# A change to a kernel

A Trainium2 kernel in raw Bass. Each change is traced through the code before it is run; then its result is given, and at the end why.

## The inputs

From the reference program:

~~~python
D_MODEL = 1024
BATCH = 1
SEQ = 256
DEPTH = 1
DEC_BATCH = 8
DEC_SEQ = 8
PAST_LEN = 2048
PAGE_SIZE = 128
MIX_WIDTH = D_MODEL
LRU_WIDTH = MIX_WIDTH // 2
SGU_WIDTH = MIX_WIDTH - LRU_WIDTH
HEAD_DIM = 64
LRU_HEADS = LRU_WIDTH // HEAD_DIM
SGU_HEADS = SGU_WIDTH // HEAD_DIM
N_OUT_GROUPS = MIX_WIDTH // HEAD_DIM
CHUNK = 128
CONV_WIDTH = 4
LRU_C = 8.0
IN_COLS = 2 * LRU_WIDTH + 2 * SGU_WIDTH
N_EXPERTS = 64
TOP_K = 8
EXPERT_DIM = D_MODEL // 4
SHARED_DIM = D_MODEL // 4
ROUTED_SCALE = 2.5
EPS = 1e-6
kernel_name = 'hymba_style_rglru_sgu_moe_adaln_step'
~~~

The reference program's inputs, by name, type and shape:

~~~text
x_prompt: float32 [1, 256, 1024]
x_sample: float32 [8, 8, 1024]
c_prompt: float32 [1, 1024]
c_sample: float32 [8, 1024]
state_lru_h: float32 [1, 8, 512]
state_conv: float32 [1, 8, 3, 512]
ada_w: float32 [1, 1024, 6144]
ada_b: float32 [1, 6144]
norm_mix_g: float32 [1, 1024]
norm_ffn_g: float32 [1, 1024]
w_in: float32 [1, 1024, 2048]
conv_w: float32 [1, 4, 512]
conv_b: float32 [1, 512]
gate_r_w: float32 [1, 8, 64, 64]
gate_r_b: float32 [1, 512]
gate_i_w: float32 [1, 8, 64, 64]
gate_i_b: float32 [1, 512]
lru_lambda: float32 [1, 512]
sgu_norm_g: float32 [1, 512]
sgu_w: float32 [1, 8, 128, 128]
sgu_b: float32 [1, 8, 128]
out_norm_g: float32 [1, 1024]
w_out: float32 [1, 1024, 1024]
router_w: float32 [1, 1024, 64]
router_bias: float32 [1, 64]
exp_w_gate: float32 [1, 64, 1024, 256]
exp_w_up: float32 [1, 64, 1024, 256]
exp_w_down: float32 [1, 64, 256, 1024]
shared_w_gate: float32 [1, 1024, 256]
shared_w_up: float32 [1, 1024, 256]
shared_w_down: float32 [1, 256, 1024]
final_norm_g: float32 [1024]
~~~

## The kernel

This version passes the check below. Parts that the changes do not touch are left out, as marked.

~~~python
from contextlib import ExitStack
import concourse.bass as bass
from concourse import mybir
F32 = mybir.dt.float32
U32 = mybir.dt.uint32
BF16 = mybir.dt.bfloat16
I32 = mybir.dt.int32
ALU = mybir.AluOpType
ACT = mybir.ActivationFunctionType
AX = mybir.AxisListType.X
P = 128
D = 1024
KT = D // P
NPR = 256
NB, NT = 8, 8
T = NPR + NB * NT
TILES = [(0, 128), (128, 128), (256, 64)]
W = 512
CW = 4
CT = W // P
NE = 64
FE = 256
NSEQ = 9
EPS = 1e-6
HALF = D // 2
OOB = 2 * D
SLOTS = 4
# ... lines 28 to 31 left out
ROUND = 128
ROUNDS = -(-T // ROUND)
SEG = NPR + CW - 1
SS = NT + CW - 1
def build(nc, io):
    with ExitStack() as ctx:
# ... lines 38 to 44 left out
        acc_rows = [nc.dram_tensor(f"acc_rows{b}", [2 * T, HALF], F32).ap() for b in range(2)]
        xn_half = xn_rows.rearrange("t (h n) -> (t h) n", h=2)
        gu = [sb(f"gu{s}", [P, KT, 512]) for s in range(SLOTS)]
# ... lines 48 to 50 left out
        xn = sb("xn", [P, 3, D])
        xT = sb("xT", [P, KT, T])
        mb = sb("mb", [P, 2, 2, D])
        gmod = sb("gmod", [P, 2, D])
        gn = sb("gn", [P, D])
        sh = sb("sh", [P, 3, D])
# ... lines 57 to 77 left out
        dnf = dn[:, :, :].rearrange("p s n -> p (s n)")
# ... lines 79 to 94 left out
        gnf = part(2 * P).rearrange("p (j n) -> p j n", j=2)
# ... lines 96 to 100 left out
        adab = shf[:, 1024:2560].rearrange("p (j n) -> p j n", j=12)
# ... lines 102 to 104 left out
        xnf = xn[:, :, :].rearrange("p t n -> p (t n)")
        us = xnf[:, 0:1536].rearrange("p (t n) -> p t n", t=3)
        vv = xnf[:, 1536:3072].rearrange("p (t n) -> p t n", t=3)
        crow = gmod[0:NSEQ, 0, :]
# ... lines 109 to 139 left out
        prod = mbf[:, 1984:2176].rearrange("p (t e) -> p t e", t=3)
        posk = mbf[:, 2176:2182].rearrange("p (a t) -> p a t", a=2)
        mv = mbf[:, 2304:3072].rearrange("p (a t e c) -> p a t e c", a=2, t=3, c=2)
# ... lines 143 to 155 stand in the diff
        s = {n: sem(n) for n in names}
        ld_piece = [sem(f"ld_piece{i}") for i in range(SLOTS)]
        ld_gu = [sem(f"ld_gu{i}") for i in range(SLOTS)]
        ld_dn = [sem(f"ld_dn{i}") for i in range(SLOTS)]
# ... lines 160 to 163 left out
        acc_back = [sem(f"acc_back{t}") for t in range(3)]
        dve_link, act_link = sem("dve_link"), sem("act_link")
        mix_p = io["ada_w"][0].rearrange("(p k) n -> p k n", k=KT)
        ada_p = io["ada_w"][0].rearrange("(p k) (j n) -> j p k n", k=KT, n=512)
        win_p = io["w_in"][0].rearrange("(k p) (j n) -> j p k n", p=P, n=512)
        wout_p = io["w_out"][0].rearrange("(k p) (j n) -> j p k n", p=P, n=512)
        eg = io["exp_w_gate"][0].rearrange("e (p k) f -> e p (k f)", k=KT)
# ... lines 171 to 177 stand in the diff
        E_NO = NP + 1
        SH_SLOT = SH_NO % SLOTS
        def used(n):
            if n == SH_NO:
                return s["sh_ready"], 3
            kind, j = PIECES[n]
            if kind == "mix":
                return s["mix_used"], j + 1
            if kind == "ada":
                return s["mod_ready"], j - 3
            if kind == "in":
                return s["prj_ready"], prj_no[[("xa", CT - 1), ("ga", CT - 1), ("u", 2), ("v", 2)][j]] + 1
            return s["wout_ready"], 5
        def gslot(u):
            return (E_NO + u) % SLOTS
        def dslot(u):
            return (1 + u) % SLOTS
        TP = {}
        for n in (["c", "gb", "bs"] + [f"x{t}{h}" for t in range(3) for h in range(2)] + ["ch", "w0", "w1", "ws"]
                  + [f"g{c}" for c in range(CT)] + ["s0", "s1", "s2", "y0", "y1", "y2", "hc"]
# ... lines 198 to 201 left out
        PRJ = ([("xa", c) for c in range(CT)] + [("ga", c) for c in range(CT)] + [("r", c) for c in range(CT)]
               + [("i", c) for c in range(CT)] + [("v", t) for t in range(3)] + [("u", t) for t in range(3)])
        prj_no = {n: i for i, n in enumerate(PRJ)}
        def prj_bank(n):
# ... lines 206 to 212 stand in the diff
        vrs = small[:, 9:12]
        s8 = small[:, 12:16]
        lam = chT[:, :, 39]
# ... lines 216 to 219 left out
        def over_e(ap):
            return ap.rearrange("p (t o) -> p t o", o=1).to_broadcast([P, 3, NE])
        block = ctx.enter_context(nc.Block())
        @block.sync
        def _(sync):
            sync.dma_start(crow[0:1, :], io["c_prompt"]).then_inc(s["ld_c"], 16)
            sync.dma_start(crow[1:NSEQ, :], io["c_sample"]).then_inc(s["ld_c"], 16)
# ... lines 227 to 241 stand in the diff
                if n >= SLOTS:
# ... lines 243 to 251 stand in the diff
                               io[name][0].rearrange("(p k) f -> p k f", k=KT)).then_inc(ld_shared_gu, 16)
            def load_gu(r, i, u):
                g = r * NE + i * U + u
                if isinstance(g, int) and g < SLOTS:
                    sync.wait_ge(*used(E_NO + g - SLOTS))
                else:
                    sync.wait_ge(s["gu_done"], g - (SLOTS - 1))
# ... lines 259 to 261 left out
            def load_dn(r, i, u):
                g = r * NE + i * U + u
                if isinstance(g, int) and g == SLOTS - 1:
                    sync.wait_ge(s["sh_down_ready"], 5)
                elif not (isinstance(g, int) and g < SLOTS):
                    sync.wait_ge(s["y_ready"], g - (SLOTS - 1))
# ... lines 268 to 272 left out
            sync.wait_ge(s["ya_done"], CT)
            sync.wait_ge(s["mix_free"], 1)
            sync.dma_start(dn[:, 0, :], io["shared_w_down"][0].rearrange("(p j) n -> p (j n)", j=2)).then_inc(ld_shared_dn, 16)
# ... lines 276 to 285 left out
                for u in range(U):
                    load_gu(0, i, u)
                    load_dn(0, *back(i, u))
# ... lines 289 to 295 stand in the diff
                        if u:
                            load_dn(r, 0, u - 1)
                    with sync.Fori(1, NE // U) as i:
                        for u in range(U):
# ... lines 300 to 308 stand in the diff
                t0, n = TILES[t]
                sync.wait_ge(s["out_done"], turn + 1)
                dst = io["y_prompt"][0, t0:t0 + n, :] if t < 2 else io["y_sample"].rearrange("b t n -> (b t) n")
                sync.dma_start(dst, xn[0:n, t, :]).then_inc(s["fin_step"], 16)
            sync.wait_ge(s["fin_step"], 48)
            sync.wait_ge(s["out_small"], 64)
            sync.wait_ge(s["v_out"], 16)
        @block.gpsimd
        def _(pool):
            pool.memset(ident[:, :], 0.0).then_inc(s["consts"], 1)
            pool.memset(ones[:, :], 1.0).then_inc(s["consts"], 1)
            pool.memset(upper[:, :], 1.0).then_inc(s["consts"], 1)
            pool.wait_ge(s["consts"], 3)
            pool.affine_select(out=ident[:, :], in_=ident[:, :], compare_op=ALU.not_equal, fill=1.0, base=0,
                               pattern=[[-1, P]], channel_multiplier=1).then_inc(s["consts"], 1)
            pool.affine_select(out=upper[:, :], in_=upper[:, :], compare_op=ALU.is_gt, fill=0.0, base=0,
                               pattern=[[1, P]], channel_multiplier=-1).then_inc(s["consts"], 1)
            pool.iota(tokc[:, :], allow_small_or_imprecise_dtypes=True, pattern=[[2 * P, 3]], base=-OOB, channel_multiplier=2).then_inc(s["consts"], 1)
            def put_mods(m0, m1, done):
                for g in range(4):
                    pool.dma_start(mod_rows[:, m0 * D:m1 * D].rearrange("q (j g n) -> q j g n", g=4, n=P)[:, :, g, :],
                                   mods[32 * g:32 * g + NSEQ, 2 * m0:2 * m1, :]).then_inc(s[done], 16)
            def get_mods(m, full, samples, done):
                pool.dma_start(full, mod_rows[0:1, m * D:(m + 1) * D].to_broadcast([P, D])).then_inc(s[done], 16)
                pool.dma_start(samples, mod_rows[1:NSEQ, m * D:(m + 1) * D].rearrange("q (o n) -> q o n", o=1).to_broadcast([NB, NT, D])).then_inc(s[done], 16)
            pool.wait_ge(s["blk_zero"], 3)
# ... lines 335 to 340 stand in the diff
            pool.wait_ge(s["ld_wsn"], 16 * NB)
            pool.affine_select(out=wsn[0:64, :, :], in_=wsn[0:64, :, :], compare_op=ALU.is_ge, fill=0.0, base=0,
# ... lines 343 to 346 left out
            get_mods(2, gmod[:, 0, :], gmod[0:64, 1, :], "gm_in")
# ... lines 348 to 353 left out
            pool.dma_start(io["v_sample"].rearrange("o b t n -> (o b t) n"), vv[0:64, 2, :]).then_inc(s["v_out"], 16)
# ... lines 355 to 357 left out
            pool.dma_start(io["h_prompt"].rearrange("o b n -> (o b) n"), hrow[0:1, :]).then_inc(s["out_small"], 16)
            pool.dma_start(io["h_sample"].rearrange("o b n -> (o b) n"), hrow[1:9, :]).then_inc(s["out_small"], 16)
            pool.dma_start(io["conv_prompt"].rearrange("o b j n -> (o b j) n"), hrow[9:12, :]).then_inc(s["out_small"], 16)
            pool.dma_start(io["conv_sample"].rearrange("o b j n -> (o b j) n"), hrow[12:36, :]).then_inc(s["out_small"], 16)
            pool.wait_ge(s["mix_free"], 1)
            pool.memset(et[:, 0:2048], 0.0).then_inc(s["xg_zero"], 1)
            for t, (t0, n) in enumerate(TILES):
                pool.wait_ge(s["xn_ready"], t + 1)
                pool.dma_start(xn_rows[t0:t0 + n, :], xn[0:n, t, :]).then_inc(s["tok_written"], 16)
            pool.wait_ge(s["gf_wrote"], 64)
            get_mods(5, gmod[:, 0, :], gmod[0:64, 1, :], "gf_in")
            pool.iota(iota_s[:, 0:P], allow_small_or_imprecise_dtypes=True, pattern=[[1, P]], base=0, channel_multiplier=0).then_inc(s["iota_in"], 1)
# ... lines 370 to 377 left out
            def is_full(r, i, u):
                return pool.value_load(cnt_i[0:1, bass.ds(i * U + u, 1)], min_val=0, max_val=T) > (r * ROUND + 64)
# ... lines 380 to 395 left out
            def scatter(r, i, u):
# ... lines 397 to 402 left out
                pool.indirect_dma_start(acc_rows[u % 2], bass.IndirectOffsetOnAxis(ap=idx[:, u, 0:1], axis=0),
# ... lines 404 to 407 left out
                with pool.If(full):
                    pool.indirect_dma_start(acc_rows[u % 2], bass.IndirectOffsetOnAxis(ap=idx[:, u, 1:2], axis=0),
# ... lines 410 to 419 left out
            def rounds(r):
                moving(r)
                if r == 0:
                    pool.wait_ge(s["flags"], 1)
                    pool.wait_ge(s["tok_written"], 48)
                    pool.wait_ge(s["xg_zero"], 1)
                    pool.wait_ge(s["acc_zeroed"], 32)
                for u in range(AHEAD):
                    gather(r, 0, u)
                body(r, 0, first=True)
                with pool.Fori(1, NE // U - 1) as i:
# ... lines 431 to 451 stand in the diff
            def link(ins):
                nl[0] += 1
                ins.then_inc(act_link, 1)
                act.wait_ge(act_link, nl[0])
            rows = [(0, io["state_conv"][0].rearrange("b j n -> (b j) n")), (24, io["state_lru_h"][0]), (32, io["conv_w"][0]),
                    (36, io["conv_b"]), (37, io["gate_r_b"]), (38, io["gate_i_b"]), (39, io["lru_lambda"]),
                    (40, io["out_norm_g"][:, 0:W])]
            for r0, src in rows:
                act.dma_start(chrow[r0:r0 + src.shape[0], :], src).then_inc(s["ld_ch"], 16)
            act.wait_ge(s["ld_c"], 32)
            act.activation(crow, crow, ACT.Silu).then_inc(s["csilu"], 1)
            act.dma_start(gbrow[0:8], io["norm_mix_g"][0].rearrange("(k p) -> k p", p=P)).then_inc(s["ld_gb"], 16)
            act.dma_start(gbrow[8:16], io["sgu_b"][0]).then_inc(s["ld_gb"], 16)
            act.wait_ge(s["adab_zero"], 1)
            for j in range(4):
                act.dma_start(adam[32 * j:32 * j + NSEQ], io["ada_b"][:, 512 * j:512 * (j + 1)].to_broadcast([NSEQ, 512])).then_inc(s["ld_adam"], 16)
            act.wait_ge(s["blk_zero"], 3)
            for wt, name in ((wr, "gate_r_w"), (wi, "gate_i_w")):
# ... lines 470 to 481 stand in the diff
                act.activation(xn[0:n, t, :], x[0:n, t, :], ACT.Square, accum_out=ssq[0:n, t:t + 1]).then_inc(s["sumsq"], 1)
            act.wait_ge(s["rs_in"], 4)
            act.activation(rstd, rstd, ACT.Sqrt).then_inc(s["rstd_ready"], 1)
            act.wait_ge(s["rstd_ready"], 1)
            act.activation(xn[:, 1, :], x[:, 1, :], ACT.Copy, scale=rstd[:, 1:2]).then_inc(s["xn_done"], 1)
            def xT_back(name, t):
                t0, n = TILES[t]
                for h in range(2):
                    act.wait_ge(s["tp_ready"], TP[f"{name}{t}{h}"] + 1)
                    act.activation(xT[:, 4 * h:4 * h + 4, t0:t0 + n],
# ... lines 492 to 500 left out
            def prj(kind, n):
                act.wait_ge(s["prj_ready"], prj_no[(kind, n)] + 1)
                return prj_bank((kind, n))
            act.wait_ge(s["conv_step"], 1)
            for c in range(CT):
                b = prj("xa", c)
                link(act.activation(xap[:, c, CW - 1:SEG], b[:, 0:NPR], ACT.Copy))
                act.activation(xap[:, c, SEG:].rearrange("p (b j) -> p b j", b=NB)[:, :, CW - 1:],
# ... lines 509 to 515 stand in the diff
                act.activation(ii[:, c, :], prj("i", c)[:, 0:T], ACT.Sigmoid, bias=chT[:, c, 38:39]).then_inc(s["prj_evac"], 1)
            act.wait_ge(s["prj_evac"], prj_no[("i", CT - 1)] + 1)
            act.wait_ge(s["softp"], 15)
            for c in range(CT):
                act.activation(aa[:, c, :], rr[:, c, :], ACT.Exp, scale=s8[:, c:c + 1]).then_inc(s["expd"], 1)
            act.wait_ge(s["expd"], CT)
            for c in range(CT):
# ... lines 523 to 526 left out
            def gelu(kind, dst):
                for t, (t0, n) in enumerate(TILES):
                    b = prj(kind, t)
# ... lines 530 to 536 left out
            for t, (t0, n) in enumerate(TILES):
                act.wait_ge(s["prj_evac"], prj_no[("v", t)] + 1)
# ... lines 539 to 545 left out
            for t, (t0, n) in enumerate(TILES):
                act.wait_ge(s["yb_step"], 7 * t + 6)
                act.activation(small[0:n, 16:24], small[0:n, 16:24], ACT.Sqrt).then_inc(s["yb_sqrt"], 1)
            for t, (t0, n) in enumerate(TILES):
                act.wait_ge(s["tp_ready"], TP[f"y{t}"] + 1)
                act.activation(xT[:, 4:8, t0:t0 + n], tp_bank(f"y{t}")[:, :].rearrange("p (k n) -> p k n", k=4)[:, :, 0:n],
                               ACT.Copy).then_inc(s["tp_evac"], 1)
            for t, (t0, n) in enumerate(TILES):
# ... lines 554 to 580 left out
            def shared_out(t):
                n = TILES[t][1]
                for c in range(2):
                    act.wait_ge(s["sh_down_ready"], min(2 * t + c, 4) + 1)
                    b = bank[5 + c][:, :] if t < 2 else bank[5][64 * c:64 * c + 64, :]
                    act.activation(sh[0:n, t, c * HALF:(c + 1) * HALF], b, ACT.Copy).then_inc(s["sh_evac"], 1)
# ... lines 587 to 618 left out
            def rounds(r):
                spread_table(r)
                if r == 0:
                    shared_act(2)
                    act.wait_ge(s["out_small"], 64)
                    for t in range(3):
                        shared_out(t)
                xt1(r, 0, 0)
                body(r, 0, first=True)
                with act.Fori(1, NE // U - 1) as i:
                    body(r, i)
                body(r, NE // U - 1, last=True)
# ... lines 631 to 646 stand in the diff
        @block.tensor
        def _(pe):
            def tp_wait(n):
# ... lines 650 to 652 left out
            def piece(kind, j):
                n = piece_no[(kind, j)]
                pe.wait_ge(ld_piece[n % SLOTS], 16 * (n // SLOTS + 1))
                return gu[n % SLOTS]
            def ada(j):
                w = piece("ada", j)
# ... lines 659 to 665 left out
            def prj_wait(kind, n):
                no = prj_no[(kind, n)]
                if no >= 4:
                    pe.wait_ge(s["prj_evac"], no - 3)
# ... lines 670 to 685 stand in the diff
                    if t < 2:
                        mm = pe.matmul(b[:, 0:width], xT[:, k, t0:t0 + n], w[:, k, :], start=(k == 0), stop=(k == KT - 1))
                    else:
                        for c in range(2):
                            mm = pe.matmul(b[64 * c:64 * c + 64, 0:width // 2], xT[:, k, t0:t0 + n],
                                           w[:, k, c * width // 2:(c + 1) * width // 2], start=(k == 0), stop=(k == KT - 1))
                return mm
            def tokens(kind, j):
                w = piece("in", j)
                for t in range(3):
                    tile_product(prj_wait(kind, t), t, w, W).then_inc(s["prj_ready"], 1)
            pe.wait_ge(s["consts"], 6)
            pe.wait_ge(s["csilu"], 1)
            pe.wait_ge(s["consts_v"], 5)
            b = tp_wait("c")
            for k in range(KT):
                mm = pe.transpose(b[:, 32 * k:32 * k + NSEQ], crow[:, k::KT], ident[0:NSEQ, 0:NSEQ])
            mm.then_inc(s["tp_ready"], 1)
            pe.wait_ge(s["ld_gb"], 32)
            pe.wait_ge(s["sel_in"], 1)
# ... lines 706 to 708 left out
            def turn(name, done, t):
                t0, n = TILES[t]
# ... lines 711 to 714 left out
                for h in range(2):
                    b = tp_wait(f"{name}{t}{h}")
                    for k in range(4):
                        mm = pe.transpose(b[:, k * P:k * P + n], xn[0:n, t, (4 * h + k) * P:(4 * h + k + 1) * P], ident[0:n, 0:n])
                    mm.then_inc(s["tp_ready"], 1)
            def mix(n):
                w = piece("mix", n).rearrange("p k n -> p (k n)")
                for k in range(2):
                    for j in range(4):
                        mm = pe.matmul(bank[0][32 * j:32 * j + 32, :], cT[:, 2 * n + k, :],
                                       w[:, k * 2 * D + j * 512:k * 2 * D + (j + 1) * 512], start=(n == 0 and k == 0), stop=(n == 3 and k == 1))
                mm.then_inc(s["mix_used"], 1)
# ... lines 727 to 739 left out
            channels("xa", 0)
            pe.wait_ge(s["ld_ch"], 16 * 8)
            b = tp_wait("ch")
            for c in range(CT):
                mm = pe.transpose(b[:, 41 * c:41 * c + 41], chrow[0:41, c * P:(c + 1) * P], ident[0:41, 0:41])
            mm.then_inc(s["tp_ready"], 1)
            ada(4)
            ada(5)
            channels("ga", 1)
            ada(6)
            pe.wait_ge(s["ld_rg"], 64)
            pe.wait_ge(s["conv_done"], 1)
            for kind, wt in (("r", wr), ("i", wi)):
                if kind == "i":
                    ada(7)
                for c in range(CT):
                    pe.matmul(prj_wait(kind, c)[:, 0:T], wt[:, c, :], xc[:, c, :], start=True, stop=True).then_inc(s["prj_ready"], 1)
# ... lines 757 to 762 left out
            b = tp_wait("ws")
# ... lines 764 to 766 left out
            tokens("v", 3)
            ada(8)
            ada(9)
# ... lines 770 to 778 stand in the diff
                for g in range(8):
                    w = wT[:, g, :] if t < 2 else wsT[0:64, g, :]
                    mm = pe.matmul(b[0:n, g * 64:(g + 1) * 64], w, vv[0:n, t, g * 64:(g + 1) * 64], start=True, stop=True)
# ... lines 782 to 785 left out
            pe.wait_ge(s["ya_done"], CT)
            def wout(t, ks):
                t0, n = TILES[t]
                for c in range(2):
                    b = bank[WO_BANK[2 * t + c]] if t < 2 else bank[WO_BANK[4]]
                    if t < 2:
                        for k in ks:
                            mm = pe.matmul(b[:, :], xT[:, k, t0:t0 + n], w[c][:, k, :], start=(k == 0), stop=(k == KT - 1))
                        if ks[-1] == KT - 1:
                            mm.then_inc(s["wout_ready"], 1)
                if t == 2:
                    for k in ks:
                        for c in range(2):
                            mm = pe.matmul(b[64 * c:64 * c + 64, :], xT[:, k, t0:t0 + n], w[c][:, k, :], start=(k == 0), stop=(k == KT - 1))
                    if ks[-1] == KT - 1:
# ... lines 801 to 825 left out
            def shared_gu(t):
                tile_product(bank[4 + t], t, gu[SH_SLOT], 2 * FE).then_inc(s["sh_ready"], 1)
            def logits(t):
                t0, n = TILES[t]
# ... lines 830 to 838 left out
            tile_product(bank[4], 0, gu[SH_SLOT], 2 * FE, range(4, KT)).then_inc(s["sh_ready"], 1)
# ... lines 840 to 857 left out
            tile_product(bank[5], 1, gu[SH_SLOT], 2 * FE, range(5, KT)).then_inc(s["sh_ready"], 1)
# ... lines 859 to 889 left out
            def gate_up(r, i, u, full):
                e = r * NE + i * U + u
                pe.wait_ge(ld_gu[gslot(u)], 8 * (e - u % SLOTS) + 32)
# ... lines 893 to 920 left out
            def down(r, i, u, full):
                e = r * NE + i * U + u
                pe.wait_ge(ld_dn[dslot(u)], 4 * (e - u % SLOTS) + 16)
                pe.wait_ge(s["ht_evac"], e + 1)
                if isinstance(e, int) and e == 0:
                    pe.wait_ge(s["sh_evac"], 6)
# ... lines 927 to 955 left out
            def shared_down(t):
                t0, n = TILES[t]
# ... lines 958 to 962 left out
                mm.then_inc(s["h_ready"], 1)
# ... lines 964 to 967 left out
                else:
                    pe.wait_ge(s["sh_evac"], 2 * t)
                pe.wait_ge(s["h_evac"], t + 1)
                def product(c, j):
                    dst = bank[5 + c][:, :] if t < 2 else bank[5][64 * c:64 * c + 64, :]
                    return pe.matmul(dst, shT[:, j, 0:n], dn[:, 0, j * D + c * HALF:j * D + (c + 1) * HALF],
                                     start=(j == 0), stop=(j == 1))
                if t < 2:
                    for c in range(2):
                        product(c, 0)
                        product(c, 1).then_inc(s["sh_down_ready"], 1)
                else:
# ... lines 980 to 982 left out
                    mm.then_inc(s["sh_down_ready"], 1)
            def rounds(r):
                if r == 0:
                    shared_gu(2)
                table(r)
                if r == 0:
                    for t in range(3):
                        shared_down(t)
                    pe.wait_ge(s["flags"], 1)
                turn_x(r, 0, 0, is_full(r, 0, 0))
                body(r, 0, first=True)
                with pe.Fori(1, NE // U - 1) as i:
                    body(r, i)
                before = body(r, NE // U - 1, last=True)
                turn_h(r, NE // U - 1, U - 1, before)
# ... lines 998 to 1006 stand in the diff
            def link(ins):
                nl[0] += 1
# ... lines 1009 to 1013 left out
            dve.memset(cT[:, :, :], 0.0).then_inc(s["cT_zero"], 1)
            dve.memset(adam, 0.0).then_inc(s["adab_zero"], 1)
            dve.memset(wr, 0.0).then_inc(s["blk_zero"], 1)
            dve.memset(wi, 0.0).then_inc(s["blk_zero"], 1)
            dve.memset(wsn[0:64], 0.0).then_inc(s["blk_zero"], 1)
            dve.memset(gnf, 0.0).then_inc(s["gnf_zero"], 1)
            dve.memset(adab[:, 4:12, :], 0.0).then_inc(s["gnf_zero"], 1)
# ... lines 1021 to 1023 left out
            dve.memset(halfc[0:64, :], float(OOB)).then_inc(s["consts_v"], 1)
            dve.memset(halfc[64:P, :], float(OOB + 1)).then_inc(s["consts_v"], 1)
            dve.memset(blk[:, :], 0.0).then_inc(s["consts_v"], 1)
            dve.wait_ge(s["consts_v"], 3)
            dve.memset(blk[0:64, 0:64], 1.0 / 64).then_inc(s["consts_v"], 1)
            dve.memset(blk[64:P, 64:P], 1.0 / 64).then_inc(s["consts_v"], 1)
            dve.wait_ge(s["cT_zero"], 1)
            dve.wait_ge(s["consts"], 6)
            dve.tensor_copy(sel.rearrange("p (b t) -> p b t", b=NB), ident[0:8, 0:8].rearrange("p (o t) -> p o t", o=1).to_broadcast([8, NB, NT]))\
                .then_inc(s["sel_in"], 1)
# ... lines 1034 to 1040 stand in the diff
                dve.tensor_scalar(rstd[0:n, t:t + 1], ssq[0:n, t:t + 1], 1.0 / D, EPS, ALU.mult, ALU.add).then_inc(s["rs_in"], 1)
            dve.wait_ge(s["rs_in"], 3)
            dve.memset(rstd[64:P, 2:3], 1.0).then_inc(dve_link, 1)
# ... lines 1044 to 1046 left out
            def mod(j):
                dve.wait_ge(s["mod_ready"], j - 3)
                dve.tensor_tensor(mods[:, j, :], bank[j % 2][:, 0:P], adab[:, j, :], ALU.add).then_inc(s["mod_evac"], 1)
            dve.wait_ge(s["rstd_ready"], 1)
            for t in (0, 2):
                n = TILES[t][1]
                dve.tensor_scalar(xn[0:n, t, :], x[0:n, t, :], rstd[0:n, t:t + 1], None, ALU.mult).then_inc(s["xn_done"], 1)
            dve.wait_ge(s["ld_adam"], 64)
            dve.wait_ge(s["mix_used"], 4)
# ... lines 1056 to 1058 left out
            for j in range(2):
                dve.scalar_tensor_tensor(mixA[:, 4 * j:4 * j + 4, :], modT[:, 1, j, :, 0:NSEQ], 1.0,
                                         gnT[:, 4 * j:4 * j + 4].rearrange("p (k o) -> p k o", o=1).to_broadcast([P, 4, NSEQ]),
                                         ALU.add, ALU.mult).then_inc(s["mix_coef"], 1)
                dve.tensor_copy(mixB[:, 4 * j:4 * j + 4, :], modT[:, 0, j, :, 0:NSEQ]).then_inc(s["mix_coef"], 1)
# ... lines 1064 to 1066 left out
            def over_t(ap):
                return ap[:, :, 1:NSEQ].rearrange("p k (b o) -> p k b o", o=1).to_broadcast([P, KT, NB, NT])
# ... lines 1069 to 1073 left out
            def normed(t, done, work):
# ... lines 1075 to 1077 left out
                dve.tensor_tensor(xn[0:n, t, :].rearrange("t (k p) -> t p k", k=KT), work[0:n, :].rearrange("t (p k) -> t p k", k=KT),
# ... lines 1079 to 1081 left out
            dve.tensor_copy(chT[:, :, :], tp_get("ch")[:, 0:41 * CT].rearrange("p (c r) -> p c r", c=CT)).then_inc(s["tp_evac"], 1)
# ... lines 1083 to 1099 left out
            link(dve.scalar_tensor_tensor(sp[5], sp[5], 1.0, sp[3], ALU.add, ALU.mult))
            soft(dve.tensor_scalar(sp[0], sp[0], 0.0, -8.0, ALU.max, ALU.mult))
            soft(dve.tensor_scalar(sp[5], sp[5], -16.0, None, ALU.mult))
# ... lines 1103 to 1109 stand in the diff
            xcs = xc[:, :, NPR:].rearrange("p c (b j) -> p c b j", b=NB)
            for k in range(CW):
                for c in range(CT):
# ... lines 1113 to 1119 left out
                dve.wait_ge(s["conv_step"], 2 + 2 * CT * (k + 1))
            link(dve.tensor_copy(hc[:, :, 9:12], xap[:, :, SEG - 3:SEG]))
            dve.tensor_copy(hc[:, :, 12:36].rearrange("p c (b j) -> p c b j", b=NB), xas[:, :, :, NT:SS]).then_inc(s["conv_done"], 1)
            dve.wait_ge(s["ld_adab"], 64)
# ... lines 1124 to 1127 left out
            dve.tensor_copy(wsT[0:64], tp_get("ws")[0:64, :].rearrange("p (g q) -> p g q", g=8)).then_inc(s["tp_evac"], 1)
            dve.wait_ge(s["expd"], CT)
            dve.tensor_tensor(dd, aa, aa, ALU.mult).then_inc(s["lru_asq"], 1)
            dve.wait_ge(s["expd"], 2 * CT)
            link(dve.tensor_tensor(ii, ii, xc, ALU.mult))
            dve.wait_ge(s["lru_asq"], 1)
# ... lines 1134 to 1149 left out
            dve.wait_ge(s["prj_evac"], 2 * CT)
# ... lines 1151 to 1156 left out
            dve.wait_ge(s["ld_gnf"], 64)
            dve.scalar_tensor_tensor(mods[:, 8:10, :], mods[:, 8:10, :], 1.0, gnf, ALU.add, ALU.mult).then_inc(s["fm_scaled"], 1)
            dve.wait_ge(s["gv_sq"], 3)
            for t, (t0, n) in enumerate(TILES):
# ... lines 1161 to 1164 left out
            for c in range(CT):
                dve.tensor_scalar(dd[:, c, :], tp_get(f"g{c}")[:, 0:T], EPS, None, ALU.add).then_inc(s["tp_evac"], 1)
            dve.wait_ge(s["v_sqrt"], 1)
            dve.wait_ge(s["ld_rows"], 32)
            for t, (t0, n) in enumerate(TILES):
                dve.scalar_tensor_tensor(vv[0:n, t, :], vv[0:n, t, :], vrs[0:n, t:t + 1], vg_row[0:n, :], ALU.mult, ALU.mult).then_inc(s["v_done"], 1)
            dve.wait_ge(s["tp_evac"], TP[f"g{CT - 1}"] + 1)
            for c in range(4):
                dve.reciprocal(dd[:, c, :], dd[:, c, :]).then_inc(s["gms_eps"], 1)
            dve.memset(spare, 0.0).then_inc(s["gms_eps"], 1)
            dve.wait_ge(s["gms_sqrt"], 1)
# ... lines 1176 to 1181 stand in the diff
                def v3(ap):
                    return ap.rearrange("p (g d) -> p g d", g=8)
                sq = wnat[0:n, 0:4, :].rearrange("p g q -> p (g q)")
                bs = (bsT if t < 2 else bsS)[0:n, :].rearrange("p (g o) -> p g o", o=1).to_broadcast([n, 8, 64])
# ... lines 1186 to 1189 left out
                dve.wait_ge(s["prj_evac"], prj_no[("u", t)] + 1)
# ... lines 1191 to 1205 left out
                dve.tensor_tensor(v3(uu), v3(uu), gs.rearrange("p (g o) -> p g o", o=1).to_broadcast([n, 8, 64]), ALU.mult).then_inc(s["yb_step"], 1)
# ... lines 1207 to 1209 left out
            work = et[:, 4096 + HALF:4096 + HALF + D]
            def residual(t):
                n = TILES[t][1]
                for c in range(2):
# ... lines 1214 to 1219 left out
                    wk = work[0:n, c * HALF:(c + 1) * HALF]
# ... lines 1221 to 1223 left out
                    else:
                        dve.tensor_tensor(x[0:n, t, HALF:D], x[0:n, t, HALF:D], wk, ALU.add).then_inc(s["x2_done"], 1)
            def norm2(t):
                n = TILES[t][1]
                dve.wait_ge(s["x2_sq"], t + 1)
                dve.tensor_scalar(rstd[0:n, t:t + 1], ssq[0:n, t:t + 1], 1.0 / D, EPS, ALU.mult, ALU.add).then_inc(s["rs2_in"], 1)
# ... lines 1230 to 1232 left out
                if t == 0:
                    dve.wait_ge(s["v_out"], 16)
# ... lines 1235 to 1282 left out
            def shared_hidden(t):
# ... lines 1284 to 1287 left out
                if t:
                    dve.wait_ge(s["h_ready"], t)
                dve.tensor_tensor(shid[0:n, :].rearrange("t (j p) -> t p j", j=2), sgs[0:n, :].rearrange("t (p j) -> t p j", j=2),
                                  (bank[4 + t][0:n, FE:2 * FE] if t < 2 else up_s).rearrange("t (p j) -> t p j", j=2), ALU.mult).then_inc(s["sh_hid"], 1)
            def shared_turned(t):
                n = TILES[t][1]
                dve.wait_ge(s["h_ready"], t + 1)
                if t:
                    dve.wait_ge(s["sh_down_ready"], 2 * t)
# ... lines 1297 to 1349 left out
            def rounds(r):
                if r == 0:
                    dve.wait_ge(s["iota_in"], 1)
                for k in range(TOP):
                    one_hot(r, k)
                    if r == 0 and k == 1:
                        counts()
                    if r == 0 and k == 3:
                        shared_hidden(0)
                for u in range(AHEAD + 1):
                    index(r, 0, u)
                if r == 0:
                    for t in range(3):
                        shared_turned(t)
                        if t < 2:
                            shared_hidden(t + 1)
                xt0(r, 0, 0)
                body(r, 0, first=True)
                if r == 0:
                    dve.wait_ge(s["gf_in"], 32)
                    dve.wait_ge(s["sh_evac"], 6)
                    for t, (t0, n) in enumerate(TILES):
                        link(dve.tensor_tensor(sh[0:n, t, :], sh[0:n, t, :], gmod[0:n, t // 2, :], ALU.mult))
                        dve.tensor_tensor(x[0:n, t, :], x[0:n, t, :], sh[0:n, t, :], ALU.add).then_inc(s["pre_done"], 1)
                with dve.Fori(1, NE // U - 1) as i:
                    body(r, i)
                body(r, NE // U - 1, last=True)
                ht(r, NE // U - 1, U - 1)
                y0(r, NE // U - 1, U - 1)
            def out(t):
                n = TILES[t][1]
                turn = FIN_ORDER.index(t)
                dve.wait_ge(s["fin_rs"], 2 * turn + 1)
                dve.tensor_scalar(frs[0:n, t:t + 1], fss[0:n, t:t + 1], 1.0 / D, EPS, ALU.mult, ALU.add).then_inc(s["rs_in"], 1)
                dve.wait_ge(s["rs_in"], 4 + 2 * turn + 1)
                dve.reciprocal(frs[0:n, t:t + 1], frs[0:n, t:t + 1]).then_inc(s["rs_in"], 1)
                dve.wait_ge(s["fin_rs"], 2 * turn + 2)
# ... lines 1387 to 1411 stand in the diff
        "exp_w_down", "shared_w_gate", "shared_w_up", "shared_w_down", "final_norm_g"]
_OUTS = [("y_prompt", (1, NPR, D)), ("y_sample", (NB, NT, D)), ("h_prompt", (1, 1, W)), ("conv_prompt", (1, 1, CW - 1, W)),
         ("h_sample", (1, NB, W)), ("conv_sample", (1, NB, CW - 1, W)), ("v_sample", (1, NB, NT, W))]
def kernel(**inputs):
# ... lines 1416 to 1419 left out
    arrays, io = {}, {}
    for name in _INS:
        a = np.ascontiguousarray(inputs[name])
        arrays[f"in_{name}"] = a
        io[name] = nc.dram_tensor(f"in_{name}", a.shape, mybir.dt.from_np(a.dtype), kind="ExternalInput").ap()
    for name, shape in _OUTS:
        io[name] = nc.dram_tensor(f"out_{name}", shape, F32, kind="ExternalOutput").ap()
    build(nc, io)
    r = run(nc, [arrays], core_ids=[0])
    return tuple(r.results[0][f"out_{name}"] for name, _ in _OUTS)
~~~

## The check

Each version is built for the chip and then run in the instruction-level simulator with its race detector on. The run must end, and the outputs must be finite and agree with the reference within bounds. A version can fail by a data race, a semaphore race, a deadlock, NaN or inf, wrong values, a read of memory that it has not written, or a refusal by the build. The simulator fills memory that was never written with NaN and refuses most reads of bytes that still belong to an earlier tile. The race detector takes semaphore waits and drains, with what follows from them, as order. Queue order serves between TensorE's matmuls and transposes, except in the row-tile case below; on another engine it does not order a compute instruction's write after an earlier compute instruction's read, whatever the distance. It also counts as data races, when nothing orders them, two engines on one PSUM bank and 32-partition quadrant, reads included; two matmuls from different row tiles of one tiling mode into one bank and quadrant; and two Pool instructions in which different Q7 cores both read or both write the same 16 partitions, the cores being counted from each operand's start partition. A wait on an engine's compute instruction covers its earlier compute instructions. Most reads of SBUF or PSUM bytes last written under another tensor's name are refused, padding included.

## Change 1, to the kernel above

~~~diff
--- before.py
+++ after.py
@@ -143,13 +143,13 @@
         oh = mbf[:, 3072:3840].rearrange("p (a t n) -> p a t n", a=2, t=3)
         tt = mbf[:, 3840:4096].rearrange("p (e b c) -> p e b c", b=2, c=2)
         bank = [ctx.enter_context(nc.psum_tensor(f"bank{b}", [P, 512], F32)) for b in range(8)]
-        names = """v_out consts consts_v cT_zero blk_zero ld_c ld_x ld_ch ld_adam ld_adab ld_gb sel_in ld_gnf gnf_zero mix_used ld_rg ld_sgu ld_wsn ld_rows
+        names = """v_out consts consts_v cT_zero blk_zero ld_c ld_x ld_ch ld_adam ld_adab ld_gb ld_in0 sel_in ld_gnf gnf_zero mix_used ld_rg ld_sgu ld_wsn ld_rows
             ld_router acc_zeroed zero_ready csilu tp_ready tp_evac mod_ready mod_evac sumsq sumsq_v rs_in rstd_ready
             modT_ready mix_coef mix_s mix_v mix_a gm_wrote gm_in fm_scaled fm_wrote fm_in gf_wrote gf_in up_moved wo_moved xn_done
             xn_ready xn_free prj_ready prj_evac conv_step conv_done softp softp_exp expd lru_den lru_sqrt lru_h
             ya_sq gms_eps gms_sqrt ya_done msk gv_sq v_rs v_sqrt v_done yb_step yb_sqrt out_small wout_ready x2_done
             x2_sq rs2_in rs2 sc_done route_step routed logit_done mask_done tok_written sh_ready sh_act sh_hid
-            sh_down_ready sh_evac xg_zero adab_zero fin_pool lru_asq iota_in table_in h_ready
+            sh_down_ready sh_evac xg_zero adab_zero  lru_asq iota_in table_in h_ready
             h_evac gelu_half idx_ready xt_ready xt0_evac xt1_evac
             gu_done sg_evac up_evac hid_ready ht_ready ht_evac y_ready y0_evac y1_evac pool_go pad_set pos_shifted
             flags fin_step mk_done mv_done oh_done tb_mm tt_done pre_done fin_sq fin_rs out_done gn_fin hc_done mix_free""".split()
@@ -171,7 +171,7 @@
         eu = io["exp_w_up"][0].rearrange("e (p k) f -> e p (k f)", k=KT)
         ed = io["exp_w_down"][0].rearrange("e (p j) n -> e p (j n)", j=2)
         PIECES = ([("mix", j) for j in range(4)] + [("in", 0), ("ada", 4), ("ada", 5), ("in", 1), ("ada", 6), ("ada", 7),
-                  ("in", 3), ("ada", 8), ("ada", 9), ("in", 2), ("ada", 10), ("ada", 11), ("out", 0), ("out", 1)])
+                  ("in", 3), ("ada", 8), ("ada", 9), ("ada", 10), ("ada", 11), ("in", 2), ("out", 0), ("out", 1)])
         NP = len(PIECES)
         piece_no = {pc: n for n, pc in enumerate(PIECES)}
         SH_NO = NP
@@ -206,7 +206,7 @@
             return bank[4 + prj_no[n] % 4]
         WO_BANK = [4, 5, 6, 1, 0]
         spare = small[:, 60:61]
-        FIN_ORDER = (0, 2, 1)
+        FIN_ORDER = (0, 1, 2)
         rstd = small[:, 0:3]
         ssq = small[:, 3:6]
         vss = small[:, 6:9]
@@ -227,15 +227,16 @@
             sync.dma_start(x[:, 0:2, :], io["x_prompt"][0].rearrange("(t p) n -> p t n", p=P)).then_inc(s["ld_x"], 16)
             sync.dma_start(x[0:64, 2, :], io["x_sample"].rearrange("b t n -> (b t) n")).then_inc(s["ld_x"], 16)
             for n, (kind, j) in enumerate(PIECES):
-                if n == 5:
-                    sync.wait_ge(s["zero_ready"], 1)
-                    for b in range(2):
-                        sync.dma_start(acc_rows[b].rearrange("(p a) n -> p (a n)", p=P), dnf[:, 0:2560]).then_inc(s["acc_zeroed"], 16)
                 if n == 6:
                     sync.dma_start(wnat, io["sgu_w"][0].rearrange("g p q -> p g q")).then_inc(s["ld_sgu"], 16)
                 if n == 9:
                     sync.dma_start(vg_row, io["sgu_norm_g"].to_broadcast([P, W])).then_inc(s["ld_rows"], 16)
                     sync.dma_start(og_row, io["out_norm_g"][:, W:2 * W].to_broadcast([P, W])).then_inc(s["ld_rows"], 16)
+                if n == 14:
+                    sync.wait_ge(s["zero_ready"], 1)
+                    for b in range(2):
+                        sync.dma_start(acc_rows[b].rearrange("(p a) n -> p a n", p=P),
+                                       gn[:, 0:HALF].rearrange("p (o n) -> p o n", o=1).to_broadcast([P, 5, HALF])).then_inc(s["acc_zeroed"], 16)
                 if n == 12:
                     sync.dma_start(wrt[:, :, :], io["router_w"][0].rearrange("(p k) e -> p k e", k=KT)).then_inc(s["ld_router"], 16)
                     sync.dma_start(rbias[:, :], io["router_bias"].to_broadcast([P, NE])).then_inc(s["ld_router"], 16)
@@ -243,9 +244,14 @@
                     sync.wait_ge(*used(n - SLOTS))
                 if kind == "mix":
                     sync.dma_start(guf[n % SLOTS].rearrange("p (k n) -> p k n", k=2), mix_p[:, 2 * j:2 * j + 2, 0:2 * D]).then_inc(ld_piece[n % SLOTS], 16)
+                elif (kind, j) == ("in", 0):
+                    sync.dma_start(gu[n % SLOTS][:, 0:4, :], win_p[0][:, 0:4, :]).then_inc(ld_piece[n % SLOTS], 16)
+                    sync.dma_start(gu[n % SLOTS][:, 4:KT, :], win_p[0][:, 4:KT, :]).then_inc(s["ld_in0"], 16)
                 else:
                     src = {"ada": ada_p, "in": win_p, "out": wout_p}[kind][j]
                     sync.dma_start(gu[n % SLOTS][:, :, :], src).then_inc(ld_piece[n % SLOTS], 16)
+            sync.wait_ge(s["acc_zeroed"], 32)
+            sync.dma_start(gn[:, :], io["final_norm_g"].rearrange("(o n) -> o n", o=1).to_broadcast([P, D])).then_inc(s["gn_fin"], 16)
             sync.wait_ge(*used(SH_NO - SLOTS))
             for c, name in enumerate(("shared_w_gate", "shared_w_up")):
                 sync.dma_start(gu[SH_SLOT][:, :, c * FE:(c + 1) * FE],
@@ -289,7 +295,7 @@
             load_dn(0, NE // U - 1, U - 1)
             sync.wait_ge(s["flags"], 1)
             most = sync.value_load(cnt_i[0:1, NE:NE + 1], min_val=0, max_val=T)
-            for r in range(1, ROUNDS):
+            def more_rounds(r):
                 with sync.If(most > r * ROUND):
                     for u in range(U):
                         load_gu(r, 0, u)
@@ -300,9 +306,12 @@
                             load_gu(r, i, u)
                             load_dn(r, *back(i, u))
                     load_dn(r, NE // U - 1, U - 1)
+                    if r + 1 < ROUNDS:
+                        more_rounds(r + 1)
+            more_rounds(1)
             sync.wait_ge(s["routed"], 1)
             sync.wait_ge(s["pre_done"], 3)
-            for t, (t0, n) in (2, TILES[2]), (0, TILES[0]), (1, TILES[1]):
+            for t, (t0, n) in enumerate(TILES):
                 for b, dst in ((0, xn), (1, sh)):
                     sync.dma_start(dst[0:n, t, :], acc_rows[b][2 * t0:2 * (t0 + n), :].rearrange("(p h) n -> p (h n)", h=2)).then_inc(acc_back[t], 16)
             for turn, t in enumerate(FIN_ORDER):
@@ -335,6 +344,12 @@
             for b in range(NB):
                 pool.dma_start(wsn[8 * b:8 * b + 8, :, 8 * b:8 * b + 8],
                                io["sgu_w"][0, :, 0:NT, 0:NT].rearrange("g p q -> p g q")).then_inc(s["ld_wsn"], 16)
+            bsrc = io["ada_b"].rearrange("o (j g n) -> o j g n", j=12, g=4)
+            gsrc = io["norm_ffn_g"].rearrange("o (j g n) -> o j g n", j=2, g=4)
+            pool.wait_ge(s["gnf_zero"], 2)
+            for g in range(4):
+                pool.dma_start(adab[32 * g:32 * g + NSEQ, 4:12], bsrc[:, 4:12, g, :].to_broadcast([NSEQ, 8, P])).then_inc(s["ld_adab"], 16)
+                pool.dma_start(gnf[32 * g:32 * g + NSEQ], gsrc[:, :, g, :].to_broadcast([NSEQ, 2, P])).then_inc(s["ld_gnf"], 16)
             pool.wait_ge(s["ld_sgu"], 16)
             pool.affine_select(out=wnat, in_=wnat, compare_op=ALU.is_ge, fill=0.0, base=0,
                                pattern=[[0, 8], [-1, P]], channel_multiplier=1).then_inc(s["msk"], 1)
@@ -431,21 +446,20 @@
                     body(r, i)
                 body(r, NE // U - 1, last=True)
                 scatter(r, NE // U - 1, U - 1)
+            def scatters_landed(r):
                 for b in range(2):
                     pool.wait_ge(scattered[b], 16 * NE * (r + 1))
+            def more_rounds(r):
+                with pool.If(most > r * ROUND):
+                    rounds(r)
+                    if r + 1 < ROUNDS:
+                        more_rounds(r + 1)
+                    scatters_landed(r)
             rounds(0)
             most = pool.value_load(cnt_i[0:1, NE:NE + 1], min_val=0, max_val=T)
-            for r in range(1, ROUNDS):
-                with pool.If(most > r * ROUND):
-                    rounds(r)
+            more_rounds(1)
+            scatters_landed(0)
             pool.sem_inc(s["routed"], 1)
-            ws = xn[0:64, 2, :]
-            pool.wait_ge(acc_back[2], 32)
-            pool.tensor_tensor(ws, ws, sh[0:64, 2, :], ALU.add).then_inc(s["fin_pool"], 1)
-            pool.wait_ge(s["fin_pool"], 1)
-            pool.tensor_tensor(ws, ws, gmod[0:64, 1, :], ALU.mult).then_inc(s["fin_pool"], 1)
-            pool.wait_ge(s["fin_pool"], 2)
-            pool.tensor_tensor(ws, ws, x[0:64, 2, :], ALU.add).then_inc(s["fin_pool"], 1)
         @block.scalar
         def _(act):
             nl = [0]
@@ -470,12 +484,6 @@
                 for h in range(2):
                     act.dma_start(wt[64 * h:64 * h + 64, :, 64 * h:64 * h + 64],
                                   io[name][0].rearrange("(c h) i j -> h i c j", h=2)[h]).then_inc(s["ld_rg"], 16)
-            bsrc = io["ada_b"].rearrange("o (j g n) -> o j g n", j=12, g=4)
-            gsrc = io["norm_ffn_g"].rearrange("o (j g n) -> o j g n", j=2, g=4)
-            act.wait_ge(s["gnf_zero"], 2)
-            for g in range(4):
-                act.dma_start(adab[32 * g:32 * g + NSEQ, 4:12], bsrc[:, 4:12, g, :].to_broadcast([NSEQ, 8, P])).then_inc(s["ld_adab"], 16)
-                act.dma_start(gnf[32 * g:32 * g + NSEQ], gsrc[:, :, g, :].to_broadcast([NSEQ, 2, P])).then_inc(s["ld_gnf"], 16)
             act.wait_ge(s["ld_x"], 32)
             act.wait_ge(s["sumsq_v"], 2)
             for t, (t0, n) in enumerate(TILES):
@@ -509,7 +517,6 @@
                                b[:, NPR:T].rearrange("p (b j) -> p b j", b=NB), ACT.Copy).then_inc(s["prj_evac"], 1)
             for c in range(CT):
                 act.activation(ga[:, c, :], prj("ga", c)[:, 0:T], ACT.Gelu_apprx_tanh).then_inc(s["prj_evac"], 1)
-            act.wait_ge(s["acc_zeroed"], 32)
             for c in range(CT):
                 act.activation(rr[:, c, :], prj("r", c)[:, 0:T], ACT.Sigmoid, bias=chT[:, c, 37:38]).then_inc(s["prj_evac"], 1)
             for c in range(CT):
@@ -631,16 +638,15 @@
                 y1(r, NE // U - 1, U - 1)
             rounds(0)
             most = act.value_load(cnt_i[0:1, NE:NE + 1], min_val=0, max_val=T)
-            for r in range(1, ROUNDS):
+            def more_rounds(r):
                 with act.If(most > r * ROUND):
                     rounds(r)
-            act.dma_start(gn[:, :], io["final_norm_g"].rearrange("(o n) -> o n", o=1).to_broadcast([P, D])).then_inc(s["gn_fin"], 16)
+                    if r + 1 < ROUNDS:
+                        more_rounds(r + 1)
+            more_rounds(1)
             for t in FIN_ORDER:
                 n = TILES[t][1]
-                if t == 2:
-                    act.wait_ge(s["fin_pool"], 3)
-                else:
-                    act.wait_ge(s["fin_sq"], 3 * t + 3)
+                act.wait_ge(s["fin_sq"], 3 * t + 3)
                 act.activation(sqy[0:n, :], xn[0:n, t, :], ACT.Square, accum_out=fss[0:n, t:t + 1]).then_inc(s["fin_rs"], 1)
                 act.wait_ge(s["rs_in"], 4 + 2 * FIN_ORDER.index(t) + 2)
                 act.activation(frs[0:n, t:t + 1], frs[0:n, t:t + 1], ACT.Sqrt).then_inc(s["fin_rs"], 1)
@@ -670,16 +676,22 @@
                 return prj_bank((kind, n))
             def channels(kind, j):
                 w = piece("in", j)
-                for c in range(CT):
+                steps = [(c, range(KT)) for c in range(CT)]
+                if kind == "xa":
+                    steps = [(c, range(4)) for c in range(CT)] + [(c, range(4, KT)) for c in range(CT)]
+                for n, (c, ks) in enumerate(steps):
+                    if kind == "xa" and n == CT:
+                        pe.wait_ge(s["ld_in0"], 16)
                     b = prj_wait(kind, c)
-                    for k in range(KT):
+                    for k in ks:
                         if kind == "xa" and c == 0:
                             if k < 3:
                                 pe.wait_ge(s["mix_v"], k + 1)
                             else:
                                 pe.wait_ge(s["mix_a"], k - 2)
                         mm = pe.matmul(b[:, 0:T], w[:, k, c * P:(c + 1) * P], xT[:, k, :], start=(k == 0), stop=(k == KT - 1))
-                    mm.then_inc(s["prj_ready"], 1)
+                    if ks[-1] == KT - 1:
+                        mm.then_inc(s["prj_ready"], 1)
             def tile_product(b, t, w, width, ks=range(KT)):
                 t0, n = TILES[t]
                 for k in ks:
@@ -770,9 +782,9 @@
             pe.wait_ge(s["ya_sq"], 2)
             for c in range(CT):
                 pe.matmul(tp_wait(f"g{c}")[:, 0:T], blk[:, :], dd[:, c, :], start=True, stop=True).then_inc(s["tp_ready"], 1)
-            tokens("u", 2)
             ada(10)
             ada(11)
+            tokens("u", 2)
             pe.wait_ge(s["v_done"], 3)
             for t, (t0, n) in enumerate(TILES):
                 b = tp_wait(f"s{t}")
@@ -998,9 +1010,12 @@
                 down(r, NE // U - 1, U - 1, before)
             rounds(0)
             most = pe.value_load(cnt_i[0:1, NE:NE + 1], min_val=0, max_val=T)
-            for r in range(1, ROUNDS):
+            def more_rounds(r):
                 with pe.If(most > r * ROUND):
                     rounds(r)
+                    if r + 1 < ROUNDS:
+                        more_rounds(r + 1)
+            more_rounds(1)
         @block.vector
         def _(dve):
             nl = [0]
@@ -1034,7 +1049,7 @@
             dve.tensor_copy(cT[:, :, 0:NSEQ], tp_get("c")[:, 0:256].rearrange("p (k c) -> p k c", k=KT)[:, :, 0:NSEQ]).then_inc(s["tp_evac"], 1)
             dve.tensor_copy(gbT, tp_get("gb")[:, 0:16]).then_inc(s["tp_evac"], 1)
             dve.tensor_copy(bsS[0:64, :], tp_get("bs")[0:64, 0:8]).then_inc(s["tp_evac"], 1)
-            dve.memset(dnf[:, 0:2560], 0.0).then_inc(s["zero_ready"], 1)
+            dve.memset(gn[:, 0:HALF], 0.0).then_inc(s["zero_ready"], 1)
             dve.wait_ge(s["sumsq_v"], 2)
             dve.wait_ge(s["sumsq"], 3)
             for t, (t0, n) in enumerate(TILES):
@@ -1103,7 +1118,6 @@
             soft(dve.tensor_tensor(s8, sp[5], sp[0], ALU.add))
             dve.tensor_copy(xap[:, :, SEG:].rearrange("p c (b j) -> p c b j", b=NB)[:, :, :, 0:CW - 1],
                             chT[:, :, 0:24].rearrange("p c (b j) -> p c b j", b=NB)).then_inc(s["conv_step"], 1)
-            dve.wait_ge(s["acc_zeroed"], 32)
             dve.wait_ge(s["conv_step"], 2)
             dve.wait_ge(s["prj_evac"], CT)
             xas = xap[:, :, SEG:].rearrange("p c (b j) -> p c b j", b=NB)
@@ -1176,6 +1190,7 @@
             link(dve.tensor_tensor(ga, ga, dd, ALU.mult))
             mod(10)
             mod(11)
+            dve.wait_ge(s["prj_ready"], prj_no[("u", 2)] + 1)
             for c in range(CT):
                 dve.tensor_scalar(xT[:, c, :], ga[:, c, :], chT[:, c, 40:41], None, ALU.mult).then_inc(s["ya_done"], 1)
             for t, (t0, n) in enumerate(TILES):
@@ -1387,25 +1402,27 @@
                 dve.scalar_tensor_tensor(xn[0:n, t, :], xn[0:n, t, :], frs[0:n, t:t + 1], gn[0:n, :], ALU.mult, ALU.mult).then_inc(s["out_done"], 1)
             rounds(0)
             most = dve.value_load(cnt_i[0:1, NE:NE + 1], min_val=0, max_val=T)
-            for r in range(1, ROUNDS):
+            def more_rounds(r):
                 with dve.If(most > r * ROUND):
                     for t, (t0, n) in enumerate(TILES):
                         dve.tensor_scalar(pos[0:n, t, :], pos[0:n, t, :], -float(ROUND), None, ALU.add).then_inc(s["pos_shifted"], 1)
                     dve.wait_ge(s["pos_shifted"], 3 * r)
                     rounds(r)
+                    if r + 1 < ROUNDS:
+                        more_rounds(r + 1)
+            more_rounds(1)
             dve.wait_ge(s["gn_fin"], 16)
-            for t in range(2):
-                w = xn[:, t, :]
+            for t, (t0, n) in enumerate(TILES):
+                w = xn[0:n, t, :]
                 dve.wait_ge(acc_back[t], 32)
-                dve.tensor_tensor(w, w, sh[:, t, :], ALU.add).then_inc(s["fin_sq"], 1)
+                dve.tensor_tensor(w, w, sh[0:n, t, :], ALU.add).then_inc(s["fin_sq"], 1)
                 dve.wait_ge(s["fin_sq"], 3 * t + 1)
-                dve.tensor_tensor(w, w, gmod[:, 0, :], ALU.mult).then_inc(s["fin_sq"], 1)
+                dve.tensor_tensor(w, w, gmod[0:n, t // 2, :], ALU.mult).then_inc(s["fin_sq"], 1)
                 dve.wait_ge(s["fin_sq"], 3 * t + 2)
-                dve.tensor_tensor(w, w, x[:, t, :], ALU.add).then_inc(s["fin_sq"], 1)
+                dve.tensor_tensor(w, w, x[0:n, t, :], ALU.add).then_inc(s["fin_sq"], 1)
                 if t:
-                    out(0)
+                    out(t - 1)
             out(2)
-            out(1)
 _INS = ["x_prompt", "x_sample", "c_prompt", "c_sample", "state_lru_h", "state_conv", "ada_w", "ada_b", "norm_mix_g",
         "norm_ffn_g", "w_in", "conv_w", "conv_b", "gate_r_w", "gate_r_b", "gate_i_w", "gate_i_b", "lru_lambda",
         "sgu_norm_g", "sgu_w", "sgu_b", "out_norm_g", "w_out", "router_w", "router_bias", "exp_w_gate", "exp_w_up",
~~~

### Trace

1. The hunks in order.
 - Names: `ld_in0` is added and `fin_pool` dropped.
 - PIECES: ("ada",10) and ("ada",11) move before ("in",2).
 - FIN_ORDER becomes (0, 1, 2).
 - Sync: the acc_rows zeroing moves from n == 5 to n == 14 and reads `gn` broadcast instead of dnf. Piece ("in",0) becomes two DMAs. The `gn` load comes here from the scalar queue. The later rounds become nested Ifs. acc_back loads go in order 0, 1, 2.
 - Pool: the adab and gnf DMAs arrive from the scalar queue, the rounds are nested with `scatters_landed`, and the last sum for t = 2 leaves.
 - Scalar: the DMAs, an acc_zeroed wait and a fin_pool wait leave; the rounds are nested.
 - Tensor: the xa products run in two halves of k, ada(10) and ada(11) precede u, and the rounds are nested.
 - Vector: the zero memset goes to gn[:, 0:512], an acc_zeroed wait leaves, a prj_ready wait arrives, the rounds are nested, and the final loop covers t = 0, 1, 2.

2. Names. Do uses of `fin_pool` survive? The three Pool increments, two Pool waits and the scalar wait are all deleted. `ld_in0` has one increment of 16 and one wait for 16.

3. PIECES. The new numbering is mix 0–3, in0 4, ada4 5, ada5 6, in1 7, ada6 8, ada7 9, in3 10, ada8 11, ada9 12, ada10 13, ada11 14, in2 15, out 16 and 17, so NP is still 18. The tensor queue consumes v, ada 8, 9, 10, 11, u in that order. Piece 13 waits used(9) = mod_ready 4, piece 14 waits used(10) = v's third product, piece 15 waits used(11) = mod_ready 5, and piece 17 waits used(13) = mod_ready 7. The shared load waits used(14) = mod_ready 8, on slot 2, whose last holder is indeed ada11. Expert 0 goes to gslot 19 % 4 = 3 and waits used(15) = prj_ready of u2, the holder of slot 3. Each load waits for the reader of its own slot.

4. Piece 4 in two DMAs. Slot 0's `ld_piece` rises to 32 after mix 0 and the first half, and `piece("in",0)` waits 16 * 2 = 32. The second half counts on `ld_in0`, which the tensor queue awaits at n == CT, before any k ≥ 4. Both DMAs stand behind `wait_ge(*used(0))`. Piece 8 overwrites slot 0 only after used(4), prj_ready 4, which follows the second halves.

5. Split xa products. Steps 0–3 are c = 0..3 with k 0–3, and steps 4–7 are c = 0..3 with k 4–7. Could one group's start clear another's bits? prj_no is 0..3, so the groups sit in banks 4, 5, 6, 7; the Trainium skill's PSUM page limits the clear to one bank and the written quadrants. c = 0 waits mix_v 1, 2, 3 and mix_a 1 for k 0–3, before c = 1 reads those k; on the second pass c = 0 waits mix_a 2..5 for k 4–7. prj_ready increments only when ks ends at 7, so four in total.

6. ada(10) and ada(11) before u. Is xT now overwritten while u reads it? Previously `mod(11)` on the vector queue implied u was done; that implication is gone. The new line `dve.wait_ge(s["prj_ready"], prj_no[("u", 2)] + 1)` waits for 22 before `xT[:, c, :]` is written, which restores it.
 Could it deadlock? u2 has number 21 and waits prj_evac 18, met by scalar evacuations of v. ada(10) and ada(11) should need only the evacuations of ada8 and ada9 in banks 0 and 1 (the wait in ada is left out). mods 8 and 9 are read by the fm_scaled line, ahead of the g evacuations, so their evacuation does not depend on u. No cycle appears in the printed lines.

7. Zeroing through gn. The vector memset writes gn[:, 0:512] and increments zero_ready; sync waits for it at n = 14. acc_rows is [640, 512]; split by p = 128 it is [128, 5, 512], and the source is [128, 1, 512] broadcast to the same shape. A repeated source is allowed; the destination names each element once. Pool still waits acc_zeroed 32 before its rounds.
 The gn load follows `sync.wait_ge(s["acc_zeroed"], 32)`, so both reads have landed, and the vector queue waits gn_fin 16 before `out`. Is gn a scratch for something else between? No printed view is cut from it; the carving of vg_row, og_row and sqy is left out, so this stays an unseen point.

8. Removed acc_zeroed waits. They kept scalar and vector writes off dnf[:, 0:2560] while the DMA read it. The memset and that read are both gone. Did anything need those zeros? The convolution's left pad is signalled by conv_step 1, which the scalar queue awaits before writing xap; its writer is left out, but it could not have been the dnf memset, whose increment is zero_ready.

9. adab and gnf DMAs on Pool. They wait gnf_zero 2, which counts exactly the two vector memsets of those bytes. Readers still wait ld_adab 64 and ld_gnf 64; four DMAs of 16 each give 64. The destinations are SBUF, so a Pool DMA is legal. The vector memsets printed for gnf_zero stand early and wait for nothing printed, so Pool is not held up.

10. Nested rounds. For r = 1 and 2 each engine enters the same Ifs by the same value. Pool formerly waited for round 0's scatters before round 1; now `scatters_landed(0)` comes last. Can accumulates of two rounds meet? Ordering between scatters lies in the left-out lines of `scatter`; inside a round scatters of different experts to one buffer must already be ordered there.
 Round 1 runs only when an expert holds more than 128 of 320 tokens, against a mean of 40. When it is skipped, `scatters_landed(0)` waits 16 * 64 = 1024 on each buffer before `routed`: 32 experts with two DMAs each, if a half scatter pads its count as the old wait already demanded.

11. Final loop. For t = 0, fin_sq goes 1, 2, 3; for t = 1, 4, 5, 6; for t = 2, 7, 8, 9. Scalar waits 3, 6, 9 in order. gmod index t // 2 is 0, 0, 1, and n = 64 for t = 2 matches gmod[0:64, 1]. out(0) follows t = 1's sums, out(1) follows t = 2's, then out(2) runs; rs_in targets are 4 + 2·turn + 1 and + 2, so scalar's 6, 8, 10 are met in order. To start each Square, scalar needs fin_sq and, after the first tile, the rs_in of the tile before, which `out` gives after scalar work already issued, so no cycle.

12. Weighing. No fault follows from the printed lines. The riskiest new access is the vector write of xT after u, closed by the prj_ready 22 wait; next is gn's early use, whose sharing with unseen views is the main residue, then scatter order in rarely taken rounds. The forecast is a pass.

Verdict before the run: it passes the check (chance of passing: 75 in 100).

### Result

The version passed the check. It also gave the right result on a Trainium2 chip.

## Why change 1 passed

A near version failed with a data race:

~~~text
RaceCondition: Single-core race (core 0)
WRITE(xT) without proper synchronization with prior op READ(xT) which is PE instruction #455, but this WRITE is only synchronized with PE instructions through #454.
Prior Instruction I-6436 :  PE Matmult wait:S[prj_evac]>=16 out=[dt.float32@bank7_set:[[512, 128], [1, 512]]] in=[dt.float32@gu3_set:[[4096, 128], [1, 512]], dt.float32@xT_set:[[2560, 128], [1, 128]]] start_tensor_calc=True stop_tensor_calc=False tile_size=(128, 128) tile_position=(0, 0) 
[cut]
~~~

From that version to this one:

~~~diff
--- before.py
+++ after.py
@@ -1191,4 +1191,5 @@
             mod(10)
             mod(11)
+            dve.wait_ge(s["prj_ready"], prj_no[("u", 2)] + 1)
             for c in range(CT):
                 dve.tensor_scalar(xT[:, c, :], ga[:, c, :], chT[:, c, 40:41], None, ALU.mult).then_inc(s["ya_done"], 1)
~~~

The weak point is the swap on the tensor queue: `ada(10)` and `ada(11)` now come before `tokens("u", 2)`. The u products read all k-tiles of `xT`, and the vector queue then overwrites `xT[:, c, :]` for c = 0..3. With u first, `ada(11)` followed u in the tensor queue, so the wait for `mod_ready` 8 in the vector queue's `mod(11)` covered the reads of `xT`. After the swap `mod(11)` covers only work ahead of u.

The line `dve.wait_ge(s["prj_ready"], prj_no[("u", 2)] + 1)` waits for 22, the increment of u's last product, before the first write.

The near version differs by that line alone. Its message names a WRITE(xT) against a READ(xT) by a matmul on `bank7`, `gu3`, waiting `prj_evac` 16. That is u's first tile: number 19, bank 4 + 19 % 4 = 7, wait 19 - 3 = 16, and ("in", 2) as piece 15 in slot 3. The write was synchronized only through #454, one instruction earlier.

The rule comes from the check's statement and the message: a write on another engine needs a semaphore wait that covers the earlier read.

The trace in hindsight. The forecast was right. Step 6 decided it: it saw that `mod(11)` no longer implies u, and closed the doubt with the wait for 22. The message confirms that reading.

Step 3 is false in "piece 14 waits used(10) = v's third product, piece 15 waits used(11) = mod_ready 5" only if its counts fail; recounted, v's last number is 18, so `prj_ready` 19, and ada8 gives 8 - 3 = 5: both hold. 

Steps 6, 7, 8 and 10 rested partly on left-out lines: the wait in `ada`, the views that might share `gn`, the writer of the convolution's pad, and `scatter`. The pass settles the first three for the simulated run. Whether rounds 1 and 2 were entered is not shown, so scatter order there stays open.

To carry over. When work on one queue is reordered, check every wait on another queue that covered a read only because the awaited instruction came after it; here a write to `xT` needed its own wait on the u products.
